# A change to a kernel

A Trainium2 kernel in raw Bass. Each change is traced through the code before it is run; then its result is given, and at the end why.

## The inputs

From the reference program:

~~~python
D_MODEL = 1024
BATCH = 1
SEQ = 256
DEPTH = 2
RMS_EPS = 1e-6
L2_EPS = 1e-6
NEG_INF = -1e30
DN_HEADS = 4
DN_HEAD_DIM = 128
DN_WIDTH = DN_HEADS * DN_HEAD_DIM
DN_CONV = 4
DN_CHUNK = 64
SC_GROUPS = 4
SC_WIDTH = SC_GROUPS * 128
SC_CONV = 3
SWA_Q_HEADS = 16
SWA_KV_HEADS = 2
SWA_HEAD_DIM = 64
SWA_WINDOW = 128
SWA_BLOCK = 128
FFN_DIM = 3584
N_EXPERTS = 8
TOP_K = 2
EXPERT_DIM = 3584
EVEN_IN_SIZES = (DN_WIDTH, DN_WIDTH, DN_WIDTH,
                 DN_WIDTH,
                 DN_HEADS, DN_HEADS,
                 SC_WIDTH, SC_WIDTH, SC_WIDTH)
EVEN_IN = sum(EVEN_IN_SIZES)
EVEN_MIX = DN_WIDTH + SC_WIDTH
ODD_IN_SIZES = (SWA_Q_HEADS * SWA_HEAD_DIM, SWA_KV_HEADS * SWA_HEAD_DIM, SWA_KV_HEADS * SWA_HEAD_DIM)
ODD_IN = sum(ODD_IN_SIZES)
ODD_MIX = SWA_Q_HEADS * SWA_HEAD_DIM
kernel_name = "hybrid_deltanet_shortconv_swa_moe"
_drawn_inputs = setup_inputs
def setup_inputs(seed: int = 0) -> dict:
    key = jax.random.key(seed)
    ks = iter(jax.random.split(key, 32))
    f32 = jnp.float32
    ne = (DEPTH + 1) // 2
    no = DEPTH // 2
    def dense(shape, fan_in):
        return jax.random.normal(next(ks), shape, f32) * (fan_in ** -0.5)
    def gain(shape):
        return 1.0 + 0.05 * jax.random.normal(next(ks), shape, f32)
    x = jax.random.normal(next(ks), (BATCH, SEQ, D_MODEL), f32)
    a_init = jax.random.uniform(next(ks), (ne, DN_HEADS), f32, 1.0, 16.0)
    dt = jnp.exp(jax.random.uniform(next(ks), (ne, DN_HEADS), f32,
                                    float(np.log(1e-3)), float(np.log(1e-1))))
    return {
        "x": x,
        "ev_norm1": gain((ne, D_MODEL)),
        "ev_w_in": dense((ne, D_MODEL, EVEN_IN), D_MODEL),
        "ev_conv_qkv": dense((ne, DN_CONV, 3 * DN_WIDTH), DN_CONV),
        "ev_a_log": jnp.log(a_init),
        "ev_dt_bias": dt + jnp.log(-jnp.expm1(-dt)),
        "ev_o_norm": gain((ne, DN_HEAD_DIM)),
        "ev_conv_sc": dense((ne, SC_CONV, SC_WIDTH), SC_CONV),
        "ev_w_out": dense((ne, EVEN_MIX, D_MODEL), EVEN_MIX),
        "ev_norm2": gain((ne, D_MODEL)),
        "ev_ffn_w1": dense((ne, D_MODEL, FFN_DIM), D_MODEL),
        "ev_ffn_w3": dense((ne, D_MODEL, FFN_DIM), D_MODEL),
        "ev_ffn_w2": dense((ne, FFN_DIM, D_MODEL), FFN_DIM),
        "od_norm1": gain((no, D_MODEL)),
        "od_w_in": dense((no, D_MODEL, ODD_IN), D_MODEL),
        "od_q_norm": gain((no, SWA_HEAD_DIM)),
        "od_k_norm": gain((no, SWA_HEAD_DIM)),
        "od_sinks": 0.5 * jax.random.normal(next(ks), (no, SWA_Q_HEADS), f32),
        "od_w_out": dense((no, ODD_MIX, D_MODEL), ODD_MIX),
        "od_norm2": gain((no, D_MODEL)),
        "od_router": dense((no, D_MODEL, N_EXPERTS), D_MODEL),
        "od_moe_w1": dense((no, N_EXPERTS, D_MODEL, EXPERT_DIM), D_MODEL),
        "od_moe_w3": dense((no, N_EXPERTS, D_MODEL, EXPERT_DIM), D_MODEL),
        "od_moe_w2": dense((no, N_EXPERTS, EXPERT_DIM, D_MODEL), EXPERT_DIM),
    }
def setup_inputs(seed=0):
    import zlib
    import numpy as np
    out = dict(_drawn_inputs(seed))
    spreads = {}
    factors = {'od_q_norm': 2.837, 'od_k_norm': 2.747, 'od_sinks': 16.594}
    for name, (base, spread) in spreads.items():
        noise = np.random.default_rng([zlib.crc32(name.encode()), seed]).standard_normal(out[name].shape)
        drawn = base * np.exp(spread * noise) if base else spread * noise
        out[name] = __import__('jax').numpy.asarray(drawn.astype(out[name].dtype))
    for name, factor in factors.items():
        out[name] = (out[name] * factor).astype(out[name].dtype)
    return out
~~~

## The kernel

This version passes the check below. Parts that the changes do not touch are left out, as marked.

~~~python
from contextlib import ExitStack
import numpy as np
import concourse.bass as bass
from concourse import mybir
F32 = mybir.dt.float32
F32R = mybir.dt.float32r
I32 = mybir.dt.int32
U32 = mybir.dt.uint32
ALU = mybir.AluOpType
ACT = mybir.ActivationFunctionType
AX = mybir.AxisListType
P = 128
D = 1024
T = 256
TT = T // P
KD = D // P
H = 4
GW = 512
F = 3584
NF = F // GW
FC = GW // P
NE = 8
CAP = 3 * P // 4
PASSES = -(-T // CAP)
QH, KVH, HD = 16, 2, 64
GRP = QH // KVH
UNIT = KD * GW
HALF = UNIT // 2
NS = 3
EPS = 1e-6
NEG = -1e30
LEVELS = 6
# ... lines 33 to 36 left out
U_ROUTER = U_OUT1 + 2
U_MOE = U_ROUTER + 1
U_PASS = 3 * NF * NE
EVEN_COL = {U_Q: 0, U_K: 512, U_V: 1024, U_Z: 1536, U_BG: 2056, U_CG: 2568, U_XIN: 3080}
C_ID, C_UI, C_US, C_ONE, C_IOTA, C_TOK, C_MAIN = 0, 128, 256, 384, 512, 640, 642
# ... lines 42 to 62 left out
def band(t, k, n):
    return t[:, 0:k * n].rearrange("p (k n) -> p k n", k=k)
def build_program(nc, a, out):
    with ExitStack() as ctx:
# ... lines 67 to 70 left out
        raw = [sb(f"raw{s}", [P, UNIT]) for s in range(NS)]
        whi = [sb(f"whi{s}", [P, UNIT], F32R) for s in range(NS)]
        wlo = [sb(f"wlo{s}", [P, UNIT], F32R) for s in range(NS)]
        xres = sb("xres", [P, TT, D])
        hThi = sb("hThi", [P, KD, T], F32R)
        hTlo = sb("hTlo", [P, KD, T], F32R)
        aThi = sb("aThi", [P, TT, FC, P], F32R)
        aTlo = sb("aTlo", [P, TT, FC, P], F32R)
        slot_tok = sb("slot_tok", [P, PASSES * NE + 1], U32)
        slot_gate = sb("slot_gate", [P, PASSES * NE + 1])
# ... lines 81 to 86 left out
        ident, upper, strict, ones, iota = (cst[:, c:c + P] for c in (C_ID, C_UI, C_US, C_ONE, C_IOTA))
# ... lines 88 to 138 left out
        sil = ar(2048, TT, GW)
        actf = ar(3072, TT, GW)
# ... lines 141 to 160 left out
        ps = [ctx.enter_context(nc.psum_tensor(f"ps{n}", [P, GW], F32)) for n in range(8)]
        H1, H3, TP, Y = ps[0:2], ps[2:4], ps[4:6], ps[6:8]
        def heads(t):
            return t[:, :].rearrange("p (h i) -> p h i", i=P)
        def by_slot(t):
            return t[:, 0:4 * CAP].rearrange("p (c i) -> p c i", i=CAP)
# ... lines 167 to 169 left out
        hi_ready, lo_ready, unit_used = sem("hi_ready lo_ready unit_used")
# ... lines 171 to 180 left out
        sil_ready, a_ready, aT_ps, aThi_ready, aTlo_ready, y_done = sem(
# ... lines 182 to 194 left out
        def load(sp, u, s, dst, src):
            if not (isinstance(u, int) and u < NS):
                sp.wait_ge(lo_ready, 2 * (u - NS + 1))
            sp.dma_start(dst, src).then_inc(raw_full[s], 16)
        def split_hi(act, u, s, n, size=UNIT, halves=(0, 1)):
            act.wait_ge(raw_full[s], 16 * (n + 1))
            if not (isinstance(u, int) and u < NS):
                act.wait_ge(unit_used, u - NS + 1)
            for h in halves:
                part = slice(h * size // 2, (h + 1) * size // 2)
                act.copy(whi[s][:, part], raw[s][:, part]).then_inc(hi_ready, 1)
        def split_lo(dve, u, s, size=UNIT, halves=(0, 1)):
            for h in halves:
                part = slice(h * size // 2, (h + 1) * size // 2)
                dve.wait_ge(hi_ready, 2 * u + h + 1)
                dve.tensor_tensor(wlo[s][:, part], raw[s][:, part], whi[s][:, part].bitcast(F32),
                                  ALU.subtract).then_inc(lo_ready, 1)
# ... lines 212 to 215 left out
        def product(pe, to, lhi, llo, rhi, rlo, first, last):
            pe.matmul(to, lhi, rhi, start=first, stop=False)
            pe.matmul(to, lhi, rlo, start=False, stop=False)
            return pe.matmul(to, llo, rhi, start=False, stop=last)
        def tokens_by_columns(pe, u, to, tile, n=GW, s=None, left=None, fresh=None):
            s = u % NS if s is None else s
            lh, ll = left or (hThi[:, :, tile * P:tile * P + P], hTlo[:, :, tile * P:tile * P + P])
            wh, wl = band(whi[s], KD, n), band(wlo[s], KD, n)
# ... lines 224 to 252 left out
        def dve_root(dve, n, link):
            dve.wait_ge(n_sq, TT + 4 * n)
            link(dve.tensor_tensor(ss, parts[:, 0], parts[:, 1], ALU.add))
            dve.tensor_scalar(ss, ss, 1.0 / D, EPS, ALU.mult, ALU.add).then_inc(n_ms, 1)
# ... lines 257 to 272 left out
        def dve_first_norm(dve, link):
            for t in range(TT):
                col = slice(t, t + 1)
                dve.wait_ge(n_sq, t + 1)
                dve.tensor_scalar(ss[:, col], ss[:, col], 1.0 / D, EPS, ALU.mult, ALU.add).then_inc(n_ms, 1)
# ... lines 278 to 296 left out
        def column_block(w, c0, n=GW):
            return w.rearrange("(k p) n -> p k n", p=P)[:, :, c0:c0 + n]
        def odd_unit(u):
# ... lines 300 to 303 left out
            return band(raw[u % NS], KD, n), column_block(a[w][0], c * GW, n)
        w1f, w3f = (a[n][0].rearrange("(k p) n -> p k n", p=P) for n in ("ev_ffn_w1", "ev_ffn_w3"))
        w2f = a["ev_ffn_w2"][0].rearrange("(b c p) n -> b p c n", p=P, c=FC)
        w1m, w3m = (a[n][0].rearrange("e (k p) n -> e p k n", p=P) for n in ("od_moe_w1", "od_moe_w3"))
        w2m = a["od_moe_w2"][0].rearrange("e (b c p) n -> (e b) p c n", p=P, c=FC)
        def ffn_col(w):
            return lambda i: w[:, :, bass.ds(i * GW, GW)]
# ... lines 311 to 320 stand in the diff
        def swiglu_loads(sp, u0, w1, w3, w2):
            load(sp, u0 + 3, 0, band(raw[0], KD, GW), w3(1))
            load(sp, u0 + 4, 1, band(raw[1], FC, D), w2(0))
            with sp.Fori(2, NF) as i:
                load(sp, u0 + 3 * i - 1, 2, band(raw[2], KD, GW), w1(i))
                load(sp, u0 + 3 * i, 0, band(raw[0], KD, GW), w3(i))
                load(sp, u0 + 3 * i + 1, 1, band(raw[1], FC, D), w2(i - 1))
            load(sp, u0 + 3 * NF - 1, 2, band(raw[2], FC, D), w2(NF - 1))
        def act_silu(act, tiles, u, g):
            act.wait_ge(unit_used, u + 1)
            if not (isinstance(g, int) and g == 0):
                act.wait_ge(a_ready, g)
            rows = slice(0, CAP if tiles == 1 else P)
            for t in range(tiles):
                act.activation(sil[rows, t, :], H1[t][rows, :], ACT.Silu,
# ... lines 336 to 342 stand in the diff
                dve.wait_ge(sil_ready, g + t + 1)
                if tiles == 1:
                    dve.tensor_tensor(actf[0:CAP, t, :], sil[0:CAP, t, :], H3[t][0:CAP, :], ALU.mult).then_inc(a_ready, 1)
                else:
                    dve.scalar_tensor_tensor(actf[:, t, :], H3[t][:, :], rs[:, t:t + 1], sil[:, t, :], ALU.mult,
# ... lines 348 to 361 stand in the diff
            n = slice(half * GW, half * GW + GW)
            for c in range(FC):
                ins = product(pe, to, aThi[:, at, c], aTlo[:, at, c], wh[:, c, n], wl[:, c, n],
                              first and c == 0, last and c == FC - 1)
            return ins
# ... lines 367 to 376 left out
        PROJ = [ps[4:6], ps[6:8], ps[0:2]]
# ... lines 378 to 382 left out
        BANKS = [0, 1, 0, 1, 0, 1, 2]
        PAIR = [slice(0, 2), slice(2, 4)]
# ... lines 385 to 403 left out
        def even_scalar(act):
            act.dma_start(ident, a["consts"][:, 0:P]).then_inc(cst_in, 16)
# ... lines 406 to 410 left out
            act.copy(wabhi[:, :], wab).then_inc(wab_hi, 1)
            act_turned(act, 0, 0)
            act_turned(act, 0, 1)
            for n, part in enumerate(QUARTERS):
                act.wait_ge((first_rows, raw_full[U_Q])[n // 2], 16)
                act.copy(whi[U_Q][:, part], raw[U_Q][:, part]).then_inc(*((q_hi, 1) if n < 3 else (hi_ready, 2)))
# ... lines 417 to 420 left out
            def take(n, dst):
                act.wait_ge(unit_used, n + 1)
                for b in range(2):
                    act.copy(dst[:, PAIR[b], :], pairs(PROJ[BANKS[n]][b])).then_inc(proj_taken, 1)
# ... lines 425 to 463 left out
            for n in range(1, LEVELS):
# ... lines 465 to 467 left out
                if n in (1, 2):
                    half = PAIR[n - 1]
# ... lines 470 to 505 left out
        def even_vector(dve):
# ... lines 507 to 648 left out
            for n in range(1, LEVELS):
                last = n == LEVELS - 1
# ... lines 651 to 707 left out
        def even_tensor(pe):
# ... lines 709 to 805 left out
            def project_out(h, t, ks):
                s, tok = (U_OUT0 + h) % NS, slice(t * P, t * P + P)
                wh, wl = band(whi[s], KD, GW), band(wlo[s], KD, GW)
# ... lines 809 to 907 left out
        u0, n0 = U_FFN, U_FFN // NS
# ... lines 909 to 920 left out
        def dense_scalar(act):
# ... lines 922 to 933 left out
            def step(i, banks=H1):
                w1, w3, w2 = unit_of(i)
                split_hi(act, w3, 0, n0 + i)
                turned(i - 1, banks)
                split_hi(act, w2, 1, n0 + i)
                act_silu(act, TT, w1, 2 * i)
                split_hi(act, w1 + 3, 2, n0 + i)
# ... lines 941 to 950 left out
        def dense_vector(dve):
# ... lines 952 to 970 left out
            def step(i, banks=H1):
                w1, w3, w2 = unit_of(i)
                split_lo(dve, w3, 0)
                turned(i - 1, banks)
                split_lo(dve, w2, 1)
                split_lo(dve, w1 + 3, 2)
                dve_gate(dve, TT, w3, 2 * i)
# ... lines 978 to 989 left out
        def dense_tensor(pe):
# ... lines 991 to 996 left out
            def up_first(t, ks):
                wh, wl = band(whi[0], KD, GW), band(wlo[0], KD, GW)
# ... lines 999 to 1006 left out
            def turn(i, banks=H1):
                for t in range(TT):
                    pe.wait_ge(a_ready, 2 * i + t + 1)
                    for c in range(FC):
                        ins = pe.transpose(banks[t][:, c * P:c * P + P], actf[:, t, c * P:c * P + P], ident)
                    ins.then_inc(aT_ps, 1)
            def down_part(i, s, t, h, first, last):
                wh, wl = band(whi[s], FC, D), band(wlo[s], FC, D)
                col = slice(h * GW, h * GW + GW)
                pe.wait_ge(aTlo_ready, 2 * i + t + 1)
# ... lines 1017 to 1025 left out
            up_first(1, high).then_inc(unit_used, 1)
            up(u0 + 1, 1, H3)
            def step(i, first=False):
                w1, w3, w2 = unit_of(i)
                pe.wait_ge(sil_ready, 2 * i)
                up(w1, 2, H1, None if first else 2 * i - 2)
                pe.wait_ge(a_ready, 2 * i)
                if first:
                    turn(0, FIRST_TURN)
                up(w3, 0, H3)
                pe.wait_ge(lo_ready, 2 * w2 + 2)
                for h in range(2):
                    down_part(i - 1, 1, 0, h, first, False)
                turn(i)
                for h in range(2):
                    ins = down_part(i - 1, 1, 1, h, first, False)
                ins.then_inc(unit_used, 1)
# ... lines 1043 to 1045 left out
            pe.wait_ge(lo_ready, 2 * down_unit(NF - 1) + 2)
            for n, (t, h) in enumerate(YQ):
                ins = down_part(NF - 1, 2, t, h, False, True)
                ins.then_inc(y_done if n < 3 else unit_used, 1)
# ... lines 1050 to 1072 left out
        def ao_place(m):
            t, b = BLOCK[m]
            return slice(4 * b, 4 * b + 4), slice(t * P, t * P + P)
        KV_PS = [ps[4], ps[6]]
        def squared(c, t, hs):
            return hsq[:, t, hs] if c < 2 else ar(8448 + 1024 * t, QH // 2, HD)
        def heads_of(t, hs):
            return qkv[:, t, hs.start * HD:hs.stop * HD].rearrange("p (h d) -> p h d", d=HD)
# ... lines 1081 to 1087 stand in the diff
            act_square(act, 2, 1, 1)
            act_root(act, 2)
            hi_u(act, U_IN1 + 2)
# ... lines 1091 to 1095 left out
            act.copy(mask_r, masks).then_inc(mask_ready, 1)
            act.copy(ident_r, ident).then_inc(mask_ready, 1)
# ... lines 1098 to 1102 left out
            def exps(j, four=range(4)):
# ... lines 1104 to 1108 left out
                for h in four:
                    hh = 4 * g + h
                    at, to = (h // 2) * keys, place(h) * keys
# ... lines 1112 to 1117 left out
            for c, (col, n, hs) in enumerate(GROUPS):
                for t in range(TT):
                    if t == 0:
                        act.wait_ge(qkv_ps, c + 1)
                    else:
                        act.wait_ge(unit_used, U_IN1 + c + 1)
# ... lines 1124 to 1141 left out
            def turned_late(j):
                act.wait_ge(pT_ps, j + 1)
                act.wait_ge(av_ps, j - 1)
                act.copy(probT[j % 2][:, 4:8, :], ps[5][:, :].rearrange("p (c i) -> p c i", c=4)).then_inc(pT_late, 1)
            def take_recips(m):
                act.wait_ge(recip_ps, m + 1)
                act.wait_ge(ao_ready, m)
                act.copy(recip_cols, heads(RECIP)).then_inc(recip_taken, 1)
            def out_hi(m):
                ks, tok = ao_place(m)
                act.wait_ge(ao_ready, m + 1)
                act.copy(hThi[:, ks, tok], ao(m)).then_inc(aoT_hi, 1)
# ... lines 1154 to 1296 left out
        def odd_tensor(pe):
# ... lines 1298 to 1304 left out
            def keys_values():
                s, n = U_IN1 % NS, GROUPS[0][1]
                wh, wl = band(whi[s], KD, n), band(wlo[s], KD, n)
# ... lines 1308 to 1317 left out
            def scores(j):
# ... lines 1319 to 1324 left out
                for h in range(4):
                    hh = 4 * g + h
                    rows = slice(HD * (hh % 2), HD * (hh % 2) + HD)
                    at = (h // 2) * keys
# ... lines 1329 to 1331 left out
            def queries(t, ks):
                s, tok = (U_IN1 + 2) % NS, slice(t * P, t * P + P)
                wh, wl = band(whi[s], KD, GW), band(wlo[s], KD, GW)
# ... lines 1335 to 1364 left out
            def turn(j):
                t, g = group(j)
                pe.wait_ge(p_ready, 4 * j + 4)
                if j in (0, 2):
                    pe.wait_ge(qkv_taken, 5 + j // 2)
                for c in range(4 * (1 + t)):
                    ins = pe.transpose(ps[4 + c // 4][:, (c % 4) * P:(c % 4) * P + P],
                                       prob[j % 2][:, c * P:c * P + P], ident)
                ins.then_inc(pT_ps, 1)
# ... lines 1374 to 1395 left out
            def project_out(h, t, ks):
                s, tok = (U_OUT1 + h) % NS, slice(t * P, t * P + P)
                wh, wl = band(whi[s], KD, GW), band(wlo[s], KD, GW)
                pe.wait_ge(lo_ready, 2 * (U_OUT1 + h) + 2)
# ... lines 1400 to 1424 left out
            project_out(0, 1, range(KD)).then_inc(unit_used, 1)
            project_out(1, 1, range(KD // 2))
            pe_turn_x(pe, 3, 0)
            project_out(1, 1, range(KD // 2, KD)).then_inc(unit_used, 1)
        (rt_in, rt_exp, rank_in, rank_ps, flag_ready, sel_ready, ix_ps, ix_ready, xn_out, xg_in, xg_ps, gate_ready, xghi_ready,
# ... lines 1430 to 1436 stand in the diff
        rt_rows, rt_ps, first_sil, sil_ps = sem("rt_rows rt_ps first_sil sil_ps")
        old_in, y_half = sem("old_in y_half")
        sil_slots = actf[0:CAP, 1, :]
# ... lines 1440 to 1485 stand in the diff
            pool.wait_ge(out_added, 8)
            pool.dma_start(out_t, xres[:, :, :]).then_inc(sc_sent, 16)
            pool.wait_ge(xn_ready, 2 * TT)
            pool.dma_start(xn_rows.rearrange("(t p) d -> p t d", p=P), xn).then_inc(xn_out, 16)
            def gather(n):
                pool.wait_ge(ix_ready, n + 1)
# ... lines 1492 to 1494 left out
                pool.indirect_dma_start(xg[0:CAP], None, xn_rows, bass.IndirectOffsetOnAxis(
                    ap=slot_tok[0:CAP, n:n + 1], axis=0)).then_inc(xg_in, 16)
            def scatter_add(n):
                pool.wait_ge(ys_ready, 2 * n + 2)
# ... lines 1499 to 1502 left out
            def gather_sums(n):
                pool.wait_ge(xg_ps, n + 1)
                pool.wait_ge(sc_sent, 16 * n + 16)
                pool.indirect_dma_start(xg[0:CAP], None, out[0], bass.IndirectOffsetOnAxis(
                    ap=slot_tok[0:CAP, n:n + 1], axis=0)).then_inc(old_in, 16)
            def scatter(n):
                pool.wait_ge(ys_ready, 2 * n + 2)
# ... lines 1510 to 1528 left out
        def experts_scalar(act):
            act_turned(act, 3, 1)
            act_square(act, 3, 1, 1)
            act_root(act, 3)
            hi_u(act, U_MOE + 1)
# ... lines 1534 to 1576 stand in the diff
                    for t in range(TT):
                        act.activation(sil[:, t, :], H1[t][:, :], ACT.Silu, scale=rs[:, t:t + 1]).then_inc(first_sil, 1)
                    split_hi(act, U_MOE + NS, 0, uses(0, 0) + 1, halves=(0,))
                    gathered(0, FIRST)
                    act.wait_ge(sil_ps, 1)
                    act.copy(sil_slots, H3[1][0:CAP, :]).then_inc(sil_ready, 1)
                    split_hi(act, U_MOE + NS, 0, uses(0, 0) + 1, halves=(1,))
# ... lines 1584 to 1597 stand in the diff
            with act.If(more == 1):
                for q in range(1, PASSES):
                    moe(q)
            act.nop()
        def experts_vector(dve):
# ... lines 1603 to 1609 left out
            dve.wait_ge(unit_used, U_ROUTER + 1)
# ... lines 1611 to 1652 left out
            def select(q, e, n):
                if not (isinstance(n, int) and n == 0):
                    dve.wait_ge(ix_ps, n)
                    dve.wait_ge(sel_ready, 2 * n)
                link2(dve.tensor_copy(rcol, slot_of[:, :, bass.ds(e, 1)].rearrange("p t n -> p (t n)")), n)
                for t in range(TT):
                    dve.tensor_scalar(slots_of(t), iota[:, 0:CAP], float(CAP * q), rcol[:, t:t + 1], ALU.add,
                                      ALU.is_equal).then_inc(sel_ready, 1)
# ... lines 1661 to 1704 stand in the diff
                                      ALU.is_gt).then_inc(flag_ready, 1)
                    dve.wait_ge(unit_used, U_MOE + 2)
                    dve.wait_ge(sil_ready, tiles(0, 0, 0))
# ... lines 1708 to 1724 stand in the diff
                    col = slice(h * GW, h * GW + GW)
# ... lines 1726 to 1732 stand in the diff
            dve.wait_ge(flag_ready, 1)
            more = dve.value_load(flag[0:1, 0:1], min_val=0, max_val=1)
            with dve.If(more == 1):
# ... lines 1736 to 1738 left out
        def experts_tensor(pe):
            pe_turn_x(pe, 3, 1)
            def dense(t, ks):
                wh, wl = band(whi[0], KD, GW), band(wlo[0], KD, GW)
                tok = slice(t * P, t * P + P)
                for k in ks:
                    if t == 0 and k % 4 == 0:
                        pe.wait_ge(lo_ready, 2 * U_MOE + k // 4 + 1)
# ... lines 1747 to 1751 left out
            wh, wl = band(whi[s], KD, NE), band(wlo[s], KD, NE)
            pe.wait_ge(lo_ready, 2 * U_ROUTER + 2)
# ... lines 1754 to 1761 left out
            ins.then_inc(unit_used, 1)
# ... lines 1763 to 1771 left out
            pe.matmul(ps[6][:, NE:2 * NE], strict, chosen[:, 1, :], start=True, stop=False)
            pe.matmul(ps[6][:, NE:2 * NE], ones, chosen[:, 0, :], start=False, stop=True)
            for t in range(TT):
# ... lines 1775 to 1791 stand in the diff
                ins.then_inc(xg_ps, 1)
            def gather_first():
                pe.wait_ge(sel_ready, TT)
                pe.wait_ge(xn_ready, 2 * TT)
                for k in range(KD):
                    for t in range(TT):
                        ins = pe.matmul(by_slot(FIRST[k // 4])[:, k % 4, :], xn[:, t, k * P:k * P + P], slots_of(t),
                                        start=t == 0, stop=t == TT - 1)
                ins.then_inc(xg_ps, 1)
            def gather_silu():
                pe.wait_ge(first_sil, TT)
# ... lines 1803 to 1857 stand in the diff
                expert(q, 0)
# ... lines 1859 to 1865 stand in the diff
            with pe.If(more == 1):
                for q in range(1, PASSES):
                    moe(q)
            pe.nop()
        with nc.Block() as block:
            @block.sync
            def _(sp):
# ... lines 1873 to 1877 left out
            def _(pool):
                experts_gpsimd(pool)
            @block.scalar
            def _(act):
# ... lines 1882 to 1886 left out
            def _(dve):
# ... lines 1888 to 1892 left out
            def _(pe):
# ... lines 1894 to 1922 left out
~~~

## The check

Each version is built for the chip and then run in the instruction-level simulator with its race detector on. The run must end, and the outputs must be finite and agree with the reference within bounds. A version can fail by a data race, a semaphore race, a deadlock, NaN or inf, wrong values, a read of memory that it has not written, or a refusal by the build. The simulator fills memory that was never written with NaN and refuses most reads of bytes that still belong to an earlier tile. The race detector takes semaphore waits and drains, with what follows from them, as order. Queue order serves between TensorE's matmuls and transposes, except in the row-tile case below; on another engine it does not order a compute instruction's write after an earlier compute instruction's read, whatever the distance. It also counts as data races, when nothing orders them, two engines on one PSUM bank and 32-partition quadrant, reads included; two matmuls from different row tiles of one tiling mode into one bank and quadrant; and two Pool instructions in which different Q7 cores both read or both write the same 16 partitions, the cores being counted from each operand's start partition. A wait on an engine's compute instruction covers its earlier compute instructions. Most reads of SBUF or PSUM bytes last written under another tensor's name are refused, padding included.

## Change 1, to the kernel above

~~~diff
--- before.py
+++ after.py
@@ -311,10 +311,17 @@
         def moe_col(w, e):
             return lambda i: w[bass.ds(e, 1), :, :, bass.ds(i * GW, GW)].rearrange("e p k n -> p (e k) n")
         ffn_down = lambda i: w2f[bass.ds(i, 1)].rearrange("b p c n -> p (b c) n")
+        def moe_wide(w, e, p, half):
+            k0 = half * KD // 2
+            c0 = GW * (2 * p - 1)
+            return w[bass.ds(e, 1), :, k0:k0 + KD // 2, c0:c0 + D].rearrange("e p k n -> p (e k) n")
         def moe_down(e):
             return lambda i: w2m[bass.ds(e * NF + i, 1)].rearrange("b p c n -> p (b c) n")
-        def first_loads(sp, u0, w1, w3, order=(0, 1, 2)):
+        def first_loads(sp, u0, w1, w3, order=(0, 1, 2), third=None):
             for n in order:
+                if n == 2 and third is not None:
+                    load(sp, u0 + n, n, band(raw[n], KD // 2, D), third)
+                    continue
                 load(sp, u0 + n, n, band(raw[n], KD, GW), (w1(0), w3(0), w1(1))[n])
                 if order[0] and n == 1:
                     sp.wait_ge(o_ps, 2)
@@ -336,7 +343,7 @@
                                scale=1.0 if tiles == 1 else rs[:, t:t + 1]).then_inc(sil_ready, 1)
         def act_aT(act, g, at=0):
             act.wait_ge(aT_ps, g)
-            act.copy(aThi[:, at, :, 0:CAP], by_slot(TP[0])).then_inc(aThi_ready, 1)
+            act.copy(aThi[:, at, :, 0:CAP], by_slot(TP[at])).then_inc(aThi_ready, 1)
         def dve_gate(dve, tiles, u, g):
             dve.wait_ge(unit_used, u + 1)
             for t in range(tiles):
@@ -348,14 +355,14 @@
                                              ALU.mult).then_inc(a_ready, 1)
         def dve_aT(dve, g, at=0):
             dve.wait_ge(aThi_ready, g)
-            dve.tensor_tensor(aTlo[:, at, :, 0:CAP], by_slot(TP[0]), aThi[:, at, :, 0:CAP].bitcast(F32),
+            dve.tensor_tensor(aTlo[:, at, :, 0:CAP], by_slot(TP[at]), aThi[:, at, :, 0:CAP].bitcast(F32),
                               ALU.subtract).then_inc(aTlo_ready, 1)
         def pe_up(pe, u, s, to):
             tokens_by_columns(pe, u, to[:, :], 0, s=s, left=(hThi[:, :, 0:P], hTlo[:, :, 0:P])).then_inc(unit_used, 1)
-        def pe_turn(pe, g):
-            pe.wait_ge(a_ready, g + 1)
+        def pe_turn(pe, g, at=0):
+            pe.wait_ge(a_ready, g)
             for c in range(FC):
-                ins = pe.transpose(by_slot(TP[0])[:, c, :], actf[0:CAP, 0, c * P:c * P + P], ident[0:CAP, 0:CAP])
+                ins = pe.transpose(by_slot(TP[at])[:, c, :], actf[0:CAP, at, c * P:c * P + P], ident[0:CAP, 0:CAP])
             ins.then_inc(aT_ps, 1)
         def down(pe, to, s, half, first, last, at=0):
             wh, wl = band(whi[s], FC, D), band(wlo[s], FC, D)
@@ -1081,7 +1088,7 @@
         def odd_sync(sp):
             for u in (U_OUT1, U_OUT1 + 1, U_ROUTER):
                 load(sp, u, u % NS, *odd_unit(u))
-            first_loads(sp, U_MOE, moe_col(w1m, 0), moe_col(w3m, 0))
+            first_loads(sp, U_MOE, moe_col(w1m, 0), moe_col(w3m, 0), third=moe_wide(w1m, 0, 1, 0))
         def odd_scalar(act):
             act.dma_start(masks, a["consts"][:, C_MASK:C_ALL].rearrange("p (a i) -> p a i", a=2)).then_inc(mask_in, 16)
             act_turned(act, 2, 1)
@@ -1430,7 +1437,7 @@
          xglo_ready, ys_ready, sc_sent, rcol_ready) = sem(
             "rt_in rt_exp rank_in rank_ps flag_ready sel_ready ix_ps ix_ready xn_out xg_in xg_ps gate_ready xghi_ready "
             "xglo_ready ys_ready sc_sent rcol_ready")
-        FIRST, GATHER = [ps[4], ps[7]], [H1[1], H3[1]]
+        FIRST = [ps[4], ps[7]]
         G0 = 2 * NF + 1
         second = sm(468, TT)
         by_expert = Psel[0:NE].rearrange("p t i -> p (t i)")
@@ -1440,46 +1447,52 @@
         def slots_of(t):
             return Psel[:, t, 0:CAP]
         out_t = out[0].rearrange("(t p) d -> p t d", p=P)
-        def units(q, e, i):
-            u0 = U_MOE + U_PASS * q + 3 * NF * e
-            return u0 + 3 * i - 1, u0 + 3 * i, u0 + 3 * i + 1
-        def expert_down_unit(q, e):
-            return U_MOE + U_PASS * (q + 1) - 1 if isinstance(e, int) and e == NE - 1 else units(q, e, NF)[2]
+        def base(q, e):
+            return U_MOE + U_PASS * q + 3 * NF * e
         def uses(q, e):
             return (U_MOE + U_PASS * q) // NS + NF * e
+        PAIRS = range(1, NF // 2 + 1)
+        W1A = {1: 2, 2: 7, 3: 13}
+        DOWN = {0: 6, 1: 11, 2: 12, 3: 17, 4: 18, 5: 3 * NF, 6: 3 * NF + 1}
+        AT = [0, 0, 1, 0, 1, 0, 1]
         def tiles(q, e, i):
             return G0 + NF * NE * q + NF * e + i
         def gates(q, e, i):
             return tiles(q, e, i) - 1
         def experts_sync(sp):
             def moe_loads(q):
-                def step(e, i, w1):
-                    _, u, _ = units(q, e, i)
-                    load(sp, u, 0, band(raw[0], KD, GW), moe_col(w3m, e)(i))
-                    load(sp, u + 1, 1, band(raw[1], FC, D), moe_down(e)(i - 1))
-                    if w1 is not None:
-                        load(sp, u + 2, 2, band(raw[2], KD, GW), w1)
-                def expert(e, last):
-                    with sp.Fori(1, NF - 1) as i:
-                        step(e, i, moe_col(w1m, e)(i + 1))
-                    if last:
-                        step(e, NF - 1, None)
-                        return
-                    step(e, NF - 1, moe_col(w1m, e + 1)(0))
-                    u = units(q, e, NF)[1]
-                    load(sp, u, 0, band(raw[0], KD, GW), moe_col(w3m, e + 1)(0))
-                    load(sp, u + 1, 1, band(raw[1], FC, D), moe_down(e)(NF - 1))
-                    load(sp, u + 2, 2, band(raw[2], KD, GW), moe_col(w1m, e + 1)(1))
-                with sp.Fori(0, NE - 1) as e:
-                    expert(e, False)
-                expert(NE - 1, True)
-                load(sp, U_MOE + U_PASS * (q + 1) - 1, 2, band(raw[2], FC, D), moe_down(NE - 1)(NF - 1))
+                def put(e, k, source):
+                    load(sp, base(q, e) + k, k % NS, band(raw[k % NS], KD // 2, D), source)
+                def single(e):
+                    load(sp, base(q, e) - 2, 1, band(raw[1], KD, GW), moe_col(w1m, e)(0))
+                    load(sp, base(q, e) - 1, 2, band(raw[2], KD, GW), moe_col(w3m, e)(0))
+                    put(e, 0, moe_down(e - 1)(5))
+                    put(e, 1, moe_down(e - 1)(6))
+                def pair(e, p):
+                    if not (isinstance(e, int) and e == 0 and p == 1):
+                        put(e, W1A[p], moe_wide(w1m, e, p, 0))
+                    put(e, W1A[p] + 1, moe_wide(w1m, e, p, 1))
+                    put(e, W1A[p] + 2, moe_wide(w3m, e, p, 0))
+                    put(e, W1A[p] + 3, moe_wide(w3m, e, p, 1))
+                    for d in (0,) if p == 1 else (2 * p - 3, 2 * p - 2):
+                        put(e, DOWN[d], moe_down(e)(d))
+                def expert(e):
+                    if not (isinstance(e, int) and e == 0):
+                        single(e)
+                    for p in PAIRS:
+                        pair(e, p)
+                expert(0)
+                with sp.Fori(1, NE - 1) as e:
+                    expert(e)
+                expert(NE - 1)
+                put(NE, -2, moe_down(NE - 1)(5))
+                put(NE, -1, moe_down(NE - 1)(6))
             moe_loads(0)
             sp.wait_ge(flag_ready, 1)
             more = sp.value_load(flag[0:1, 0:1], min_val=0, max_val=1)
             with sp.If(more == 1):
                 for q in range(1, PASSES):
-                    first_loads(sp, U_MOE + U_PASS * q, moe_col(w1m, 0), moe_col(w3m, 0))
+                    first_loads(sp, U_MOE + U_PASS * q, moe_col(w1m, 0), moe_col(w3m, 0), third=moe_wide(w1m, 0, 1, 0))
                     moe_loads(q)
             sp.nop()
         def experts_gpsimd(pool):
@@ -1534,43 +1547,80 @@
             hi_u(act, U_MOE + 2)
             act.wait_ge(rt_in, 1)
             act.activation(second, second, ACT.Exp).then_inc(rt_exp, 1)
-            def gathered(n, banks=GATHER):
+            def gathered(n, banks=H1):
                 act.wait_ge(xg_ps, n + 1)
                 for b in range(2):
                     act.copy(xghi[:, 4 * b:4 * b + 4, :], by_slot(banks[b])).then_inc(xghi_ready, 1)
             def expert_out(q, e):
                 n = NE * q + e
-                act.wait_ge(unit_used, expert_down_unit(q, e) + 1)
+                act.wait_ge(unit_used, base(q, e) + DOWN[6] + 1)
                 act.wait_ge(sc_sent, 16 * n + 16)
                 for h in range(2):
                     act.activation(ys[0:CAP, h * GW:h * GW + GW], Y[h][0:CAP, :], ACT.Copy,
                                    scale=slot_gate[0:CAP, bass.ds(n, 1)]).then_inc(ys_ready, 1)
-            def step(q, e, i, before_w3=None, before_aT=None, split_w1=True, split_w3=True):
-                n0 = uses(q, e)
-                w1, w3, w2 = units(q, e, i)
-                if split_w1:
-                    split_hi(act, w1, 2, n0 + i - 1)
-                if before_w3:
-                    before_w3()
-                if split_w3:
-                    split_hi(act, w3, 0, n0 + i)
-                if before_aT:
-                    before_aT()
-                order = [lambda: act_aT(act, tiles(q, e, i - 1)), lambda: split_hi(act, w2, 1, n0 + i)]
-                for work in order if split_w1 else order[::-1]:
-                    work()
-                act_silu(act, 1, w1, gates(q, e, i))
-            def next_input(q, e):
-                act.wait_ge(unit_used, units(q, e, NF - 1)[1] + 1)
-                gathered(NE * q + e + 1)
+            def hi(q, e, k):
+                split_hi(act, base(q, e) + k, k % NS, uses(q, e) + k // NS)
+            def silu(q, e, b):
+                act.wait_ge(unit_used, base(q, e) + (W1A[(b + 1) // 2] + 2 if b else -1))
+                act.wait_ge(a_ready, gates(q, e, b))
+                act.activation(sil[0:CAP, AT[b], :], H1[AT[b]][0:CAP, :], ACT.Silu).then_inc(sil_ready, 1)
+            def aT(q, e, b):
+                act_aT(act, tiles(q, e, b), AT[b])
+            def single(q, e):
+                act.wait_ge(unit_used, base(q, e) - 4)
+                gathered(NE * q + e)
+                hi(q, e, -2)
+                aT(q, e - 1, 5)
+                hi(q, e, -1)
+                aT(q, e - 1, 6)
+                hi(q, e, 0)
+                silu(q, e, 0)
+                hi(q, e, 1)
+            def pair_1(q, e):
+                first = isinstance(e, int) and e == 0
+                if first:
+                    if q > 0:
+                        hi(q, e, 3)
+                    hi(q, e, 4)
+                    aT(q, e, 0)
+                else:
+                    hi(q, e, 2)
+                    aT(q, e, 0)
+                    hi(q, e, 3)
+                    hi(q, e, 4)
+                    expert_out(q, e - 1)
+                hi(q, e, 5)
+                silu(q, e, 1)
+                hi(q, e, 6)
+                silu(q, e, 2)
+            def pair_2(q, e):
+                hi(q, e, 7)
+                hi(q, e, 8)
+                aT(q, e, 1)
+                hi(q, e, 9)
+                aT(q, e, 2)
+                hi(q, e, 10)
+                silu(q, e, 3)
+                hi(q, e, 11)
+                silu(q, e, 4)
+                hi(q, e, 12)
+            def pair_3(q, e):
+                hi(q, e, 13)
+                aT(q, e, 3)
+                hi(q, e, 14)
+                aT(q, e, 4)
+                hi(q, e, 15)
+                hi(q, e, 16)
+                silu(q, e, 5)
+                hi(q, e, 17)
+                silu(q, e, 6)
+                hi(q, e, 18)
             def expert(q, e):
-                first = isinstance(e, int) and e == 0
-                step(q, e, 1, before_aT=None if first else lambda: expert_out(q, e - 1), split_w1=not first,
-                     split_w3=not first or q > 0)
-                with act.Fori(2, NF) as i:
-                    step(q, e, i)
-                if not (isinstance(e, int) and e == NE - 1):
-                    step(q, e, NF, before_w3=lambda: next_input(q, e))
+                if not (isinstance(e, int) and e == 0):
+                    single(q, e)
+                pair_1(q, e)
+                pair_2(q, e)
+                pair_3(q, e)
             def moe(q):
                 if q == 0:
                     act.wait_ge(unit_used, U_MOE + 1)
@@ -1584,14 +1634,18 @@
                 else:
                     for n in range(NS):
                         split_hi(act, U_MOE + U_PASS * q + n, n, uses(q, 0))
-                    gathered(NE * q)
-                    act_silu(act, 1, U_MOE + U_PASS * q, gates(q, 0, 0))
+                    gathered(NE * q, (H1[1], H3[1]))
+                    act.wait_ge(unit_used, base(q, 0) + 1)
+                    act.wait_ge(a_ready, gates(q, 0, 0))
+                    act.activation(sil[0:CAP, 0, :], H1[0][0:CAP, :], ACT.Silu).then_inc(sil_ready, 1)
                 expert(q, 0)
                 with act.Fori(1, NE - 1) as e:
                     expert(q, e)
                 expert(q, NE - 1)
-                split_hi(act, expert_down_unit(q, NE - 1), 2, uses(q, NE) - 1)
-                act_aT(act, tiles(q, NE, -1), 1)
+                hi(q, NE, -2)
+                aT(q, NE - 1, 5)
+                hi(q, NE, -1)
+                aT(q, NE - 1, 6)
             moe(0)
             act.wait_ge(flag_ready, 1)
             more = act.value_load(flag[0:1, 0:1], min_val=0, max_val=1)
@@ -1661,44 +1715,86 @@
             def link2(ins, n):
                 ins.then_inc(rcol_ready, 1)
                 dve.wait_ge(rcol_ready, n + 1)
-            def indexed(n):
+            def indexed(n, at):
                 dve.wait_ge(ix_ps, n + 1)
-                dve.tensor_copy(slot_tok[0:CAP, bass.ds(n, 1)], TP[1][0:CAP, 0:1]).then_inc(ix_ready, 1)
-                dve.tensor_copy(slot_gate[0:CAP, bass.ds(n, 1)], TP[1][0:CAP, 1:2]).then_inc(gate_ready, 1)
-            def gathered(n, banks=GATHER):
+                dve.tensor_copy(slot_tok[0:CAP, bass.ds(n, 1)], at[0:CAP, 0:1]).then_inc(ix_ready, 1)
+                dve.tensor_copy(slot_gate[0:CAP, bass.ds(n, 1)], at[0:CAP, 1:2]).then_inc(gate_ready, 1)
+            def gathered(n, banks=H1):
                 for b in range(2):
                     dve.wait_ge(xghi_ready, 2 * n + b + 1)
                     dve.tensor_tensor(xglo[:, 4 * b:4 * b + 4, :], by_slot(banks[b]),
                                       xghi[:, 4 * b:4 * b + 4, :].bitcast(F32), ALU.subtract).then_inc(xglo_ready, 1)
-            def step(q, e, i, split_w3=True, after_gate=None):
-                w1, w3, w2 = units(q, e, i)
-                if split_w3:
-                    split_lo(dve, w3, 0)
-                order = [lambda: dve_aT(dve, tiles(q, e, i - 1)), lambda: split_lo(dve, w2, 1)]
-                for work in order if split_w3 else order[::-1]:
-                    work()
-                split_lo(dve, w2 + 1, 2, halves=(0,))
-                dve_gate(dve, 1, w3, gates(q, e, i))
-                split_lo(dve, w2 + 1, 2, halves=(1,))
-                if after_gate:
-                    after_gate()
+            def lo(q, e, k):
+                split_lo(dve, base(q, e) + k, k % NS)
+            def gate_of(q, e, b):
+                dve.wait_ge(unit_used, base(q, e) + (W1A[(b + 1) // 2] + 4 if b else 0))
+                dve.wait_ge(sil_ready, tiles(q, e, b))
+                dve.tensor_tensor(actf[0:CAP, AT[b], :], sil[0:CAP, AT[b], :], H3[AT[b]][0:CAP, :],
+                                  ALU.mult).then_inc(a_ready, 1)
+            def aT(q, e, b):
+                dve_aT(dve, tiles(q, e, b), AT[b])
+            def single(q, e):
+                lo(q, e, -2)
+                gate_of(q, e - 1, 6)
+                lo(q, e, -1)
+                aT(q, e - 1, 5)
+                lo(q, e, 0)
+                aT(q, e - 1, 6)
+                lo(q, e, 1)
+                gate_of(q, e, 0)
+            def pair_1(q, e):
+                if not (isinstance(e, int) and e == 0):
+                    lo(q, e, 2)
+                    lo(q, e, 3)
+                    aT(q, e, 0)
+                    lo(q, e, 4)
+                else:
+                    lo(q, e, 4)
+                    aT(q, e, 0)
+                lo(q, e, 5)
+                if not (isinstance(e, int) and e == NE - 1):
+                    select(q, e + 1, NE * q + e + 1)
+                lo(q, e, 6)
+            def pair_2(q, e):
+                lo(q, e, 7)
+                gate_of(q, e, 1)
+                if not (isinstance(e, int) and e == NE - 1):
+                    indexed(NE * q + e + 1, H1[0])
+                lo(q, e, 8)
+                gate_of(q, e, 2)
+                lo(q, e, 9)
+                aT(q, e, 1)
+                lo(q, e, 10)
+                aT(q, e, 2)
+                lo(q, e, 11)
+                lo(q, e, 12)
+                gate_of(q, e, 3)
+            def pair_3(q, e):
+                lo(q, e, 13)
+                gate_of(q, e, 4)
+                lo(q, e, 14)
+                aT(q, e, 3)
+                lo(q, e, 15)
+                aT(q, e, 4)
+                lo(q, e, 16)
+                lo(q, e, 17)
+                lo(q, e, 18)
+                gate_of(q, e, 5)
+                if not (isinstance(e, int) and e == NE - 1):
+                    gathered(NE * q + e + 1)
             def expert(q, e):
-                n = NE * q + e
-                first, last = (isinstance(e, int) and e == x for x in (0, NE - 1))
-                step(q, e, 1, split_w3=not first, after_gate=None if last else lambda: select(q, e + 1, n + 1))
-                step(q, e, 2, after_gate=None if last else lambda: indexed(n + 1))
-                with dve.Fori(3, NF - 1) as i:
-                    step(q, e, i)
-                step(q, e, NF - 1, after_gate=None if last else lambda: gathered(n + 1))
-                if not last:
-                    step(q, e, NF)
+                if not (isinstance(e, int) and e == 0):
+                    single(q, e)
+                pair_1(q, e)
+                pair_2(q, e)
+                pair_3(q, e)
             def moe(q):
                 n0 = NE * q
                 select(q, 0, n0)
                 if q == 0:
                     split_lo(dve, U_MOE + 1, 1)
                     gathered(0, FIRST)
-                    indexed(0)
+                    indexed(0, TP[1])
                     split_lo(dve, U_MOE + 2, 2)
                     link(dve.tensor_reduce(cnt[:, 0:1], ps[6][:, 32:32 + NE], AX.X, ALU.max))
                     dve.tensor_scalar(flag[0:1, 0:1], cnt[0:1, 0:1], float(CAP), None,
@@ -1708,17 +1804,23 @@
                     dve.tensor_tensor(actf[0:CAP, 0, :], sil_slots, H3[0][0:CAP, :], ALU.mult).then_inc(a_ready, 1)
                     split_lo(dve, U_MOE + NS, 0)
                 else:
-                    indexed(n0)
+                    indexed(n0, TP[1])
                     for n in range(NS):
                         split_lo(dve, U_MOE + U_PASS * q + n, n)
-                    gathered(n0)
+                    gathered(n0, (H1[1], H3[1]))
                     split_lo(dve, U_MOE + U_PASS * q + NS, 0)
-                    dve_gate(dve, 1, U_MOE + U_PASS * q + 1, gates(q, 0, 0))
+                    dve.wait_ge(unit_used, base(q, 0) + 2)
+                    dve.wait_ge(sil_ready, tiles(q, 0, 0))
+                    dve.tensor_tensor(actf[0:CAP, 0, :], sil[0:CAP, 0, :], H3[0][0:CAP, :], ALU.mult).then_inc(a_ready, 1)
                 expert(q, 0)
                 with dve.Fori(1, NE - 1) as e:
                     expert(q, e)
                 expert(q, NE - 1)
-                dve_aT(dve, tiles(q, NE, -1), 1)
+                gate_of(q, NE - 1, 6)
+                lo(q, NE, -2)
+                aT(q, NE - 1, 5)
+                lo(q, NE, -1)
+                aT(q, NE - 1, 6)
                 n = n0 + NE - 1
                 dve.wait_ge(old_in, 16 * q + 16)
                 for h in range(2):
@@ -1726,7 +1828,7 @@
                     if h == 0:
                         dve.wait_ge(y_half, q + 1)
                     else:
-                        dve.wait_ge(unit_used, expert_down_unit(q, NE - 1) + 1)
+                        dve.wait_ge(unit_used, base(q, NE))
                     dve.scalar_tensor_tensor(ys[0:CAP, col], Y[h][0:CAP, :], slot_gate[0:CAP, n:n + 1], xg[0:CAP, col], ALU.mult,
                                              ALU.add).then_inc(ys_ready, 1)
             moe(0)
@@ -1775,17 +1877,17 @@
                 ins = pe.matmul(ps[6][:, 32:32 + NE], ones, chosen[:, t, :], start=t == 0, stop=t == 1)
             ins.then_inc(rank_ps, 1)
             dense(1, late).then_inc(unit_used, 1)
-            def index(q, e):
+            def index(q, e, at):
                 n = NE * q + e
                 pe.wait_ge(sel_ready, 2 * n + 2)
                 if not (isinstance(n, int) and n == 0):
                     pe.wait_ge(gate_ready, n)
                 for t in range(TT):
-                    ins = pe.matmul(TP[1][0:CAP, 0:2], slots_of(t),
+                    ins = pe.matmul(at[0:CAP, 0:2], slots_of(t),
                                     tok_gate[:, t, bass.ds(e, 1), :].rearrange("p n c -> p (n c)"),
                                     start=t == 0, stop=t == 1)
                 ins.then_inc(ix_ps, 1)
-            def turn_in(n, banks=GATHER):
+            def turn_in(n, banks=H1):
                 pe.wait_ge(xg_in, 16 * n)
                 for k in range(KD):
                     ins = pe.transpose(by_slot(banks[k // 4])[:, k % 4, :], xg[0:CAP, k * P:k * P + P], ident[0:CAP, 0:CAP])
@@ -1803,55 +1905,87 @@
                 for t in range(TT):
                     ins = pe.matmul(H3[1][0:CAP, :], slots_of(t), sil[:, t, :], start=t == 0, stop=t == TT - 1)
                 ins.then_inc(sil_ps, 1)
-            def down_product(g, u, s, first, last, at=0, turn_next=None, half=None):
-                pe.wait_ge(aTlo_ready, g)
+            def up_pair(q, e, k, to, half):
+                u, s = base(q, e) + k, k % NS
+                wh, wl = band(whi[s], KD // 2, D), band(wlo[s], KD // 2, D)
+                for k in range(KD // 2):
+                    if k % 2 == 0:
+                        pe.wait_ge(lo_ready, 2 * u + k // 2 + 1)
+                    for c in range(2):
+                        n = slice(c * GW, c * GW + GW)
+                        at = half * KD // 2 + k
+                        ins = product(pe, to[c][:, :], hThi[:, at, 0:P], hTlo[:, at, 0:P], wh[:, k, n], wl[:, k, n],
+                                      at == 0, at == KD - 1)
+                ins.then_inc(unit_used, 1)
+            def down_product(q, e, b, half=None):
+                u, s = base(q, e) + DOWN[b], DOWN[b] % NS
+                if isinstance(e, int) and e == NE - 1 and b >= 5:
+                    u, s = base(q, NE) + b - 7, (b - 7) % NS
+                pe.wait_ge(aTlo_ready, tiles(q, e, b))
                 pe.wait_ge(lo_ready, 2 * u + 2)
                 for h in range(2):
-                    ins = down(pe, Y[h][:, :], s, h, first, last, at)
-                    if h == 0 and turn_next is not None:
-                        pe_turn(pe, turn_next)
+                    ins = down(pe, Y[h][:, :], s, h, b == 0, b == NF - 1, AT[b])
                     if h == 0 and half is not None:
                         ins.then_inc(half, 1)
                 ins.then_inc(unit_used, 1)
-            def step(q, e, i, after_w1=None, gath=None, y_free=None, stop=False, turn_last=False, ending=False):
-                w1, w3, w2 = units(q, e, i)
-                pe.wait_ge(sil_ready, gates(q, e, i))
-                pe_up(pe, w1, 2, H1[0])
-                if turn_last:
-                    pe_turn(pe, gates(q, e, i - 1))
-                if after_w1:
-                    after_w1()
-                pe_up(pe, w3, 0, H3[0])
-                if gath:
-                    gath()
-                if y_free is not None and not (isinstance(y_free, int) and y_free == 0):
-                    pe.wait_ge(ys_ready, 2 * y_free)
-                down_product(tiles(q, e, i - 1), w2, 1, y_free is not None, stop, turn_next=gates(q, e, i) if ending else None)
-                if not ending:
-                    pe_turn(pe, gates(q, e, i))
+            def turn(q, e, b):
+                pe_turn(pe, tiles(q, e, b), AT[b])
+            def single(q, e):
+                pe.wait_ge(xglo_ready, 2 * (NE * q + e) + 2)
+                pe.wait_ge(sil_ready, gates(q, e, 0))
+                pe_up(pe, base(q, e) - 2, 1, H1[0])
+                pe_up(pe, base(q, e) - 1, 2, H3[0])
+                down_product(q, e - 1, 5)
+                turn(q, e, 0)
+                down_product(q, e - 1, 6)
+            def pair(q, e, p, after_w1a=None):
+                pe.wait_ge(sil_ready, gates(q, e, 2 * p - 1))
+                up_pair(q, e, W1A[p], H1, 0)
+                if after_w1a is not None:
+                    turn(q, e, after_w1a)
+                up_pair(q, e, W1A[p] + 1, H1, 1)
+                up_pair(q, e, W1A[p] + 2, H3, 0)
+                up_pair(q, e, W1A[p] + 3, H3, 1)
             def expert(q, e):
                 n = NE * q + e
                 first, last = (isinstance(e, int) and e == x for x in (0, NE - 1))
-                step(q, e, 1, y_free=n, turn_last=first)
-                step(q, e, 2, after_w1=None if last else lambda: index(q, e + 1))
-                with pe.Fori(3, NF - 1) as i:
-                    step(q, e, i)
-                step(q, e, NF - 1, gath=None if last else lambda: turn_in(n + 1), ending=last)
+                if not first:
+                    single(q, e)
+                pair(q, e, 1, after_w1a=0 if first else None)
                 if not last:
-                    pe.wait_ge(xglo_ready, 2 * n + 4)
-                    step(q, e, NF, stop=True)
+                    pe.wait_ge(sil_ready, tiles(q, e, 2))
+                    index(q, e + 1, H1[0])
+                if not (isinstance(n, int) and n == 0):
+                    pe.wait_ge(ys_ready, 2 * n)
+                down_product(q, e, 0)
+                turn(q, e, 1)
+                if not last:
+                    pe.wait_ge(gate_ready, n + 2)
+                pair(q, e, 2, after_w1a=2)
+                down_product(q, e, 1)
+                turn(q, e, 3)
+                down_product(q, e, 2)
+                turn(q, e, 4)
+                pair(q, e, 3)
+                if not last:
+                    pe.wait_ge(sil_ready, tiles(q, e, 6))
+                    turn_in(n + 1)
+                down_product(q, e, 3)
+                turn(q, e, 5)
+                down_product(q, e, 4)
+                turn(q, e, 6)
             def moe(q):
                 n0 = NE * q
                 u = U_MOE + U_PASS * q
                 if q == 0:
                     gather_first()
-                    index(0, 0)
+                    index(0, 0, TP[1])
                     gather_silu()
                     pe.wait_ge(xglo_ready, 2)
                     pe_up(pe, u + 1, 1, H3[0])
                 else:
-                    index(q, 0)
-                    turn_in(n0)
+                    index(q, 0, TP[1])
+                    turn_in(n0, (H1[1], H3[1]))
                     pe.wait_ge(xglo_ready, 2 * n0 + 2)
                     pe_up(pe, u, 0, H1[0])
                     pe_up(pe, u + 1, 1, H3[0])
@@ -1859,7 +1993,8 @@
                 with pe.Fori(1, NE - 1) as e:
                     expert(q, e)
                 expert(q, NE - 1)
-                down_product(tiles(q, NE, -1), expert_down_unit(q, NE - 1), 2, False, True, at=1, half=y_half)
+                down_product(q, NE - 1, 5)
+                down_product(q, NE - 1, 6, half=y_half)
             moe(0)
             pe.wait_ge(flag_ready, 1)
             more = pe.value_load(flag[0:1, 0:1], min_val=0, max_val=1)
~~~

### Trace

1. Hunks in the diff's order.
 - `moe_wide` and `first_loads(..., third=)`: unit 2 becomes a [4 k × 1024] half of w1 in `raw[2]`.
 - `act_aT`, `dve_aT`, `pe_turn`: bank `TP[at]`, tile `actf[..., at]`; `pe_turn` waits `a_ready` for `g`, not `g + 1`.
 - `odd_sync` passes `third`. `GATHER` goes; `units` and `expert_down_unit` become `base`, `W1A`, `DOWN`, `AT`.
 - `experts_sync`: new load order over `raw[0..2]`, `raw_full`, `lo_ready`.
 - `experts_scalar`: `hi`, `silu`, `aT`, `single`, `pair_1..3`; `hi_ready`, `sil_ready`, `aThi_ready`.
 - `experts_vector`: `lo`, `gate_of`, `aT`, `indexed(n, at)` and the same stages; `lo_ready`, `a_ready`, `aTlo_ready`.
 - `experts_tensor`: `index(.., at)`, `up_pair` into `H1`/`H3`, `down_product`, `turn`; `unit_used`, `aT_ps`, `ix_ps`.

2. Numbering. `NF` = 7, so an expert owns 21 units and a pass 168. For expert 0 the relative units are 0 w1, 1 w3, 2 to 5 pair 1, 6 down 0, 7 to 10 pair 2, 11 and 12 downs 1 and 2, 13 to 16 pair 3, 17 and 18 downs 3 and 4. Units 19 and 20 are the next expert's singles (`base(q, e) - 2`, `- 1`), 21 and 22 downs 5 and 6, and 23 is its pair 1. For the last expert, `put(NE, -2)` and `put(NE, -1)` are 166 and 167 of the pass. Slots: -2 % 3 = 1 and -1 % 3 = 2, matching `load(..., 1, ...)` and `load(..., 2, ...)`. `uses(q, e) + k // NS` gives u // 3, with -2 // 3 = -1. The load numbering is consistent.

3. Shapes. p = 1 takes columns 512 to 1535, p = 3 takes 2560 to 3583, the last of 3584. `band(raw, 4, 1024)` covers 4096 elements, the whole `UNIT`. In `up_pair`, k = 0, 1 sit in half 0 and k = 2, 3 in half 1, agreeing with `2 * u + k // 2 + 1`. The reuse of the name `k` in the loop comes after `u, s` are set, so it does no harm. Each bank `to[c]` is 512 columns, with its own start at `at == 0` and stop at `at == 7`.

4. Order of the counting semaphores by unit. TensorE uses 2, 3, 4, 5, 6, 7 to 10, 11, 12, 13 to 16, 17, 18, 19, 20, 21, 22. ScalarE's `hi` calls and VectorE's `lo` calls each run upward in the same sequence; for q = 0 unit 3 is split in `moe`, and `pair_1` begins at 4. So `hi_ready` and `lo_ready` identify units correctly, and a wait for unit 7 can be met only by the instructions that split unit 7.

5. Tile counts. `G0` is 15. The dense part's turn waits `2 * i + t + 1` on `a_ready`, so it leaves 14 after 7 steps of 2. Gate 0 of expert 0 makes it 15 = `tiles(0, 0, 0)`; gate b makes `a_ready` = 15 + b. Then `pe_turn(pe, tiles(b), AT[b])` with `wait_ge(a_ready, g)` asks for exactly its own gate. The change from `g + 1` to `g` is compensated, since the old caller passed `gates`.

6. Is the early part of expert 0 safe on PSUM? `pair(0, 0, 1)` waits `sil_ready` for 15, the copy out of `H3[1]`, before writing `H1[0]` and `H1[1]`; the earlier silu reads of `H1` precede that copy on ScalarE. `turn(0)` waits `a_ready` 15 before the writes to `H3`, so gate 0's read of `H3[0]` is over. These banks close.

7. Now `silu` on ScalarE for the second block of a pair:
 `act.wait_ge(a_ready, gates(q, e, b))`
 with `gates` = `tiles(...) - 1`. For q = 0, e = 0, b = 1 it asks for 15, gate 0. That is met from `moe`, where `actf[0:CAP, 0, :]` is written with `.then_inc(a_ready, 1)`. For b = 2 it asks for 16, which is gate 1. Does VectorE reach gate 1 while ScalarE stands there?

8. ScalarE from `pair_1` on, for e = 0: `hi 4`, `aT 0`, `hi 5`, `silu 1`, `hi 6`, `silu 2`, then `pair_2`: `hi 7`, `hi 8`, `aT 1`.
 VectorE from `pair_1` on: `lo 4`, `aT 0`, `lo 5`, `select`, `lo 6`, then `pair_2`: `lo 7`, `gate_of 1`, `indexed`, `lo 8`, `gate_of 2`.
 Gate 1 stands behind `lo(q, e, 7)`. That is `split_lo`, which begins `dve.wait_ge(hi_ready, 2 * u + h + 1)`; at u = base + 7 it needs the first half of `hi 7`.

9. `hi 7` is a ScalarE instruction behind `silu 2` in the same program. The Trainium skill's PSUM material gives ScalarE and VectorE queues as strict FIFO, so a blocked wait is not passed by later work. Step 4 shows no other increment can raise `hi_ready` to 2(base + 7) + 1. So the cycle is: `silu 2` waits for `a_ready` 16, made by gate 1; gate 1 stands behind `lo 7`; `lo 7` waits for `hi 7`; `hi 7` stands behind `silu 2`.

10. Could some other instruction bring `a_ready` to 16? After block 0 the only printed increments of the MoE are `gate_of` and the single q > 0 line. TensorE only reads it. Could the count have started one higher? Then `pe_turn` at 15 and the old `act_silu` at `gates` would have been one tile early; the dense waits start from zero and give 14. The base holds, and the cycle stays.

11. The other pairs. `silu 4` waits `tiles(3)`, gate 3, which VectorE issues after `lo 12`, while ScalarE's `hi 12` follows `silu 4`. `silu 6` waits gate 5, after `lo 18`, while `hi 18` follows `silu 6`. Both repeat the same shape, but neither is reached.

12. Other engines at that point. TensorE can finish units 2 to 5, then `pe.wait_ge(sil_ready, tiles(q, e, 2))` blocks `index`, since 17 needs `silu 2`. Loads stop at `lo_ready`. Nothing outside the cycle releases it.

13. Is anything met earlier? `H1[0]` as the `index` bank is only written after that block. The wide `moe_wide` access uses `ds` of one expert and a constant slice, the same kind of pattern as `moe_col`. Left-out lines (`hi_u`, the aliases of `xghi`) are not needed for the cycle. No printed race precedes it.

14. Weighing: the cycle of step 9 holds on every schedule and for every input, in the first expert of the first pass. The expected result is a run that does not end, with ScalarE at `a_ready`, VectorE at `hi_ready` and TensorE at `sil_ready`.

Verdict before the run: it deadlocks (chance of passing: 3 in 100).

### Result

The version deadlocked.

~~~text
DeadlockException: Deadlock detected!
simulate(): machine quiescent with 8 timeline(s) still parked — deadlock:
  Core 0: DVE waits for ACT, ACT waits for DVE.
  The program has branches, so an instruction said to be still to come may never run.
  Core 0: DVE is stuck at I-4216 (TensorTensor, kernel.py:210): hi_ready (Sem103) is 86 and must be >= 87. ACT I-1876 (TensorCopy, kernel.py:205) would add 1, but comes 2 instructions after I-1873, where ACT is stuck; 363 more instructions would add to it.
  Core 0: ACT is stuck at I-1873 (Activation, kernel.py:1566): a_ready (Sem133) is 15 and must be >= 16. DVE I-4221 (TensorTensor, kernel.py:1732) would add 1, but comes 3 instructions after I-4216, where DVE is stuck; 61 more instructions would add to it.
  Core 0: PL is stuck at I-1036 (EventSemaphore, just before kernel.py:1508): ix_ready (Sem225) is 1 and must be >= 2. DVE I-4223 (TensorCopy, kernel.py:1720) would add 1, but comes 4 instructions after I-4216, where DVE is stuck; 7 more instructions would add to it.
  Core 0: PE is stuck at I-8730 (EventSemaphore, just before kernel.py:1886): sil_ready (Sem132) is 16 and must be >= 17. ACT I-1873 (Activation, kernel.py:1566) would add 1, but ACT is stuck at it; 60 more instructions would add to it.
  Core 0: SP is stuck at I-155 (DMACopy, kernel.py:198): lo_ready (Sem104) is 86 and must be >= 88. DVE I-4216 (TensorTensor, kernel.py:210) would add 1, but DVE is stuck at it; 363 more instructions would add to it.
~~~

## Trying a fix

Step 9 found this cycle: ACT's `silu 2` needs `a_ready` 16 but reads 15, while DVE's `lo 7` needs `hi_ready` 87 but reads 86. Block 2 uses `sil[..., 1, :]`, free of gate 1. Blocks 2 to 6 need only gate b - 2, which also cures step 11's pairs.

~~~diff
--- before.py
+++ after.py
@@ -1563,5 +1563,5 @@
             def silu(q, e, b):
                 act.wait_ge(unit_used, base(q, e) + (W1A[(b + 1) // 2] + 2 if b else -1))
-                act.wait_ge(a_ready, gates(q, e, b))
+                act.wait_ge(a_ready, gates(q, e, b) if b < 2 else tiles(q, e, b - 2))
                 act.activation(sil[0:CAP, AT[b], :], H1[AT[b]][0:CAP, :], ACT.Silu).then_inc(sil_ready, 1)
             def aT(q, e, b):
~~~

`silu` 2, 4 and 6 now wait for gates 0, 2 and 4, issued before `lo` 7, 12 and 18. The last reader of each `sil` slot stays covered: blocks 0 and 1 keep their old wait, and gate 0 follows the previous expert's gate 6. `H1` reads keep their `unit_used` waits. Walking all engines through the expert boundary and the last expert finds no further cycle. The remaining risk is a left-out buffer alias under the newly used tile 1. Chance of passing: 83 in 100.

The patched version passed the check.

The run confirms that the cycle is gone with the rest of the change kept; the patched version was not run on a chip. The patch cures the fault by removing order. Besides blocks 2, 4 and 6, it moves blocks 3 and 5 from gates 2 and 4 to gates 1 and 3, the last readers of their tile. The run did not test those two relaxed waits alone. Nothing of the change is given up.

## Why change 1 failed

The wait before a write of `sil` has to cover the last reader of that tile. `AT` gives blocks 1 to 6 alternate tiles, so from block 2 on a wait for the gate just before is stricter than the data needs.

Before the change one tile served every block, so that wait was needed. It was harmless: in `step` ScalarE issued `split_hi(act, w1, 2, n0 + i - 1)` ahead of `act_silu`, and that was the latest split behind which VectorE's previous gate stood.

The semaphore waits are in the program and the Trainium skill's PSUM page calls both queues strict FIFO, so a chip would hang too (not run).

The trace in hindsight. The verdict before the run was right, and by the right cause. Steps 7 to 9 decided it. Step 12 also holds for TensorE and the loads.

Step 10's doubt about the start of `a_ready` is settled by the count in the message. Step 11's further cycles, at blocks 4 and 6, are real in the printed order but were not reached; the patched version lacks them, since those blocks now wait for gates 2 and 4, and its run ended. No step that decided rested on left-out lines.

To carry over. When two engines' work lists are reordered by hand into stages, set their instructions side by side in issue order: for each wait on the other engine, check that its increment does not stand behind a wait for something issued after the first wait.
